# A change to a kernel

A Trainium2 kernel in raw Bass. Each change is traced through the code before it is run; then its result is given, and at the end why.

## The inputs

From the reference program:

~~~python
D_MODEL = 1024
BATCH = 1
SEQ = 2048
DEPTH = 1
CHUNK = 64
SSD_EXPAND = 2
SSD_INNER = SSD_EXPAND * D_MODEL
SSD_HEADDIM = 64
SSD_HEADS = SSD_INNER // SSD_HEADDIM
SSD_GROUPS = 4
SSD_STATE = 128
SSD_CONV = 4
SSD_CONV_DIM = SSD_INNER + 2 * SSD_GROUPS * SSD_STATE
DT_MIN = 0.001
DT_MAX = 0.1
SC_WIDTH = D_MODEL
SC_CONV = 3
N_BRANCHES = 2
_S0 = SSD_INNER
_S1 = _S0 + SSD_CONV_DIM
_S2 = _S1 + SSD_HEADS
_S3 = _S2 + SC_WIDTH
_S4 = _S3 + SC_WIDTH
_S5 = _S4 + SC_WIDTH
IN_DIM = _S5 + N_BRANCHES * D_MODEL
IN_SPLITS = (_S0, _S1, _S2, _S3, _S4, _S5)
N_EXPERTS = 32
TOP_K = 4
EXPERT_FF = D_MODEL
SWIGLU_LIMIT = 7.0
SWIGLU_ALPHA = 1.702
DN_ALPHA = (2.0 * DEPTH) ** 0.25
DN_BETA = (8.0 * DEPTH) ** -0.25
LN_EPS = 1e-5
RMS_EPS = 1e-5
N_ADA = 6
kernel_name = 'hybrid_ssd_shortconv_moe_deepnorm'
_drawn_inputs = setup_inputs
def setup_inputs(seed: int = 0) -> dict:
    key = jax.random.key(seed)
    ks = jax.random.split(key, 26)
    L, D = DEPTH, D_MODEL
    def nrm(k, shape, scale):
        return jax.random.normal(k, shape, jnp.float32) * scale
    dt0 = jnp.exp(jax.random.uniform(ks[7], (L, SSD_HEADS), jnp.float32,
                                     minval=math.log(DT_MIN), maxval=math.log(DT_MAX)))
    return {
        'x': nrm(ks[0], (BATCH, SEQ, D), 1.0),
        'c': nrm(ks[1], (BATCH, D), 1.0),
        'w_ada': nrm(ks[2], (L, D, N_ADA * D), D ** -0.5),
        'b_ada': nrm(ks[3], (L, N_ADA * D), 0.02),
        'w_in': nrm(ks[4], (L, D, IN_DIM), D ** -0.5),
        'conv_ssd_w': nrm(ks[5], (L, SSD_CONV, SSD_CONV_DIM), SSD_CONV ** -0.5),
        'conv_ssd_b': nrm(ks[6], (L, SSD_CONV_DIM), 0.02),
        'dt_bias': dt0 + jnp.log(-jnp.expm1(-dt0)),
        'a_log': jnp.log(jax.random.uniform(ks[8], (L, SSD_HEADS), jnp.float32, minval=1.0, maxval=16.0)),
        'd_skip': 1.0 + nrm(ks[9], (L, SSD_HEADS), 0.02),
        'ssd_norm_w': 1.0 + nrm(ks[10], (L, SSD_INNER), 0.02),
        'w_ssd_out': nrm(ks[11], (L, SSD_INNER, D), DN_BETA * SSD_INNER ** -0.5),
        'conv_short_w': nrm(ks[12], (L, SC_CONV, SC_WIDTH), SC_CONV ** -0.5),
        'w_short_out': nrm(ks[13], (L, SC_WIDTH, D), DN_BETA * SC_WIDTH ** -0.5),
        'b_gate': nrm(ks[14], (L, N_BRANCHES * D), 0.02),
        'w_o': nrm(ks[15], (L, D, D), DN_BETA * D ** -0.5),
        'ln1_g': 1.0 + nrm(ks[16], (L, D), 0.02),
        'ln1_b': nrm(ks[17], (L, D), 0.02),
        'w_router': nrm(ks[18], (L, D, N_EXPERTS), D ** -0.5),
        'b_router': nrm(ks[19], (L, N_EXPERTS), 0.01),
        'w_gu': nrm(ks[20], (L, N_EXPERTS, D, 2 * EXPERT_FF), D ** -0.5),
        'b_gu': nrm(ks[21], (L, N_EXPERTS, 2 * EXPERT_FF), 0.02),
        'w_down': nrm(ks[22], (L, N_EXPERTS, EXPERT_FF, D), DN_BETA * EXPERT_FF ** -0.5),
        'b_down': nrm(ks[23], (L, N_EXPERTS, D), 0.02),
        'ln2_g': 1.0 + nrm(ks[24], (L, D), 0.02),
        'ln2_b': nrm(ks[25], (L, D), 0.02),
    }
def setup_inputs(seed=0):
    import zlib
    import numpy as np
    out = dict(_drawn_inputs(seed))
    spreads = {}
    factors = {'conv_ssd_b': 8.0,
     'd_skip': 25.625,
     'ssd_norm_w': 24.592,
     'b_gate': 8.0,
     'b_router': 4.356,
     'b_gu': 8.0,
     'b_down': 8.0,
     'ln2_g': 8.285,
     'ln2_b': 8.033}
    for name, (base, spread) in spreads.items():
        noise = np.random.default_rng([zlib.crc32(name.encode()), seed]).standard_normal(out[name].shape)
        drawn = base * np.exp(spread * noise) if base else spread * noise
        out[name] = __import__('jax').numpy.asarray(drawn.astype(out[name].dtype))
    for name, factor in factors.items():
        out[name] = (out[name] * factor).astype(out[name].dtype)
    return out
~~~

## The kernel

This version passes the check below. Parts that the changes do not touch are left out, as marked.

~~~python
import math
from contextlib import ExitStack
import concourse.bass as bass
from concourse import mybir
F32 = mybir.dt.float32
F32R = mybir.dt.float32r
I32 = mybir.dt.int32
F16 = mybir.dt.float16
U32 = mybir.dt.uint32
ALU = mybir.AluOpType
ACT = mybir.ActivationFunctionType
AX = mybir.AxisListType
P = 128
D = 1024
SEQ = 2048
KD = D // P
TT = SEQ // P
INNER = 2 * D
HEADS = 32
HD = 64
GROUPS = 4
HG = HEADS // GROUPS
# ... lines 23 to 25 left out
EXPERTS = 32
TOPK = 4
# ... lines 28 to 39 left out
N_LATE = N_SC + N_GATE
ROW_XBC = 0
ROW_Z = ROW_XBC + N_XBC
# ... lines 43 to 50 stand in the diff
ADA_G1, ADA_SH2, ADA_SC2, ADA_G2 = range(4)
ADA_FIRST = 2 * D // BANK
PAD = 56
class Shared:
    pass
def wait(eng, sem, value):
    if isinstance(value, int) and value <= 0:
        return
    eng.wait_ge(sem, value)
def apart(eng, S):
    eng.sem_inc(S.passed, 1)
def pipeline(eng, n, unroll, stages):
# ... lines 63 to 66 left out
    def one(r):
        for s in range(unroll):
            for lag, fn in stages:
                q, slot = (s - lag) // unroll, (s - lag) % unroll
                if isinstance(r, int) and not 0 <= (r + q) * unroll + slot < n:
                    continue
                fn(r + q, slot)
# ... lines 74 to 85 left out
        self.eng, self.sem, self.n, self.k = eng, sem, 0, 0
# ... lines 87 to 95 left out
    def sb(name, shape, dt=F32):
        return ctx.enter_context(nc.sbuf_tensor(f"{phase}_{name}", shape, dt))
# ... lines 98 to 113 left out
        sb, ps = stack(ctx, nc, "mod")
# ... lines 115 to 117 left out
        self.psR = ps("row", [P, BANK])
# ... lines 119 to 140 left out
def project_bank(pe, S, w_hi, w_lo, h_hi, h_lo, b, ks=range(KD)):
# ... lines 142 to 146 left out
def front(nc, A, S, sem, sems, M, h_hi, h_lo):
    with ExitStack() as ctx:
        sb, ps = stack(ctx, nc, "nin")
        R = 4
# ... lines 151 to 158 left out
        w_in = sems("nin_w", NWA)
# ... lines 160 to 172 left out
        x_in = sems("nin_x", R)
# ... lines 174 to 181 left out
        with nc.Block() as block:
# ... lines 183 to 308 left out
            def _(act):
# ... lines 310 to 312 left out
                def modulate(t):
# ... lines 314 to 321 left out
                    act.copy(h_hi[:, :, t * P:(t + 1) * P], ht[t % 2][:]).then_inc(rounded, 1)
                def keep_heads(b):
# ... lines 324 to 326 left out
                    act.copy(M.heads[:, b * BANK:(b + 1) * BANK], M.psH[0:HEADS, :]).then_inc(M.heads_kept, 1)
# ... lines 328 to 330 left out
                for t in range(TT + 2):
# ... lines 332 to 335 left out
                    if t == 4:
                        act.wait_ge(S.dt_in, 48)
                        act.copy(M.dt_hi[:], S.dt_w).then_inc(dt_rounded, 1)
                        act.wait_ge(S.prj_in, 16)
                        act.copy(S.w_hi0[:], S.prj_w[:]).then_inc(S.w_rounded, 1)
# ... lines 341 to 347 left out
            def _(dve):
# ... lines 349 to 363 left out
                def low(t):
                    dve.wait_ge(rounded, t + 1)
                    cols = slice(t * P, (t + 1) * P)
                    dve.tensor_tensor(h_lo[:, :, cols], ht[t % 2][:], h_hi[:, :, cols].bitcast(F32),
                                      ALU.subtract).then_inc(split, 1)
# ... lines 369 to 384 left out
                for t in range(TT + 3):
# ... lines 386 to 391 left out
                    if t == 4:
                        dve.wait_ge(dt_rounded, 1)
                        dve.tensor_tensor(M.dt_lo[:], S.dt_w, M.dt_hi[:].bitcast(F32), ALU.subtract).then_inc(dt_split, 1)
                        dve.wait_ge(S.w_rounded, 1)
                        dve.tensor_tensor(S.w_lo0[:], S.prj_w[:], S.w_hi0[:].bitcast(F32), ALU.subtract).then_inc(S.w_split, 1)
# ... lines 397 to 401 left out
def decay(nc, A, S, sem, sems, M, h_hi, h_lo):
    with ExitStack() as ctx:
        sb, ps = stack(ctx, nc, "dec")
# ... lines 405 to 426 left out
        with nc.Block() as block:
            @block.tensor
            def _(pe):
                steps_of(pe, M, h_hi, h_lo, slice(SEQ - P, SEQ)).then_inc(heads_done, 1)
# ... lines 431 to 446 left out
            def _(act):
# ... lines 448 to 450 left out
                act.copy(acT[:, 3 * BANK:SEQ], M.psH[0:HEADS, :]).then_inc(heads_kept, 1)
# ... lines 452 to 457 left out
                for b in range(4):
                    act.wait_ge(turned, b + 1)
                    act.copy(acT[:, b * BANK:(b + 1) * BANK], psAT[b % 2][0:HEADS, :]).then_inc(copied, 1)
# ... lines 461 to 495 left out
def project(nc, A, S, sem, sems, h_hi, h_lo, first_psum, first_sbuf):
    with ExitStack() as ctx:
        sb, _ = stack(ctx, nc, "prj")
# ... lines 499 to 509 left out
        def round_w(act, n, s, free=None):
            act.wait_ge(w_in, 16 * n + 16)
            wait(act, *(free or (done, n - 1)))
            act.copy(w_hi[s][:], w[:]).then_inc(w_rounded, 1)
        def split_w(dve, n, s, free=None):
            dve.wait_ge(w_rounded, n + 1)
            wait(dve, *(free or (done, n - 1)))
            dve.tensor_tensor(w_lo[s][:], w[:], w_hi[s][:].bitcast(F32), ALU.subtract).then_inc(w_split, 1)
        whole_tiles(nc, A, S, sem, sems, h_hi, h_lo, w_hi, w_lo, gb, params, w_split, done, load_w, round_w, split_w)
        first_psum.close()
        first_sbuf.close()
        S.yo, S.late = S.kept("y", [P, 2, BANK]), S.kept("late", [P, 3, BANK])
        scan_tiles(nc, A, S, sem, sems, h_hi, h_lo, w_hi, w_lo, gb, w_split, done, load_w, round_w, split_w)
def whole_tiles(nc, A, S, sem, sems, h_hi, h_lo, w_hi, w_lo, gb, params, w_split, done, load_w, round_w, split_w):
    with ExitStack() as ctx:
        sb, ps = stack(ctx, nc, "prj")
# ... lines 526 to 533 left out
        stored = sems("prj_stored", 2)
# ... lines 535 to 556 left out
        with nc.Block() as block:
# ... lines 558 to 599 left out
            def _(act):
# ... lines 601 to 613 left out
                def z(n, i, s):
                    ahead(n, s)
                    act.wait_ge(stored[s], 8 * (Z_STORED + i - s))
                    if isinstance(i, int) and i == N_Z - 1:
                        for b in range(TB):
# ... lines 619 to 623 left out
                            act.dma_start(S.rows_d[(ROW_Z + i) * P:(ROW_Z + i + 1) * P, cols], ob[s][:, cols]).then_inc(last_stored, 16)
                        return
                    act.activation(ob[s][:], psP[s][:], ACT.Silu).then_inc(act_out, 1)
                def short(n, i, s, part):
                    ahead(n, part)
                    if part == 0:
                        act.wait_ge(drained, n)
                        act.copy(c_sb[:], psP[part][:]).then_inc(act_part, 1)
# ... lines 632 to 689 left out
            def _(pool):
                def store(m, s):
                    apart(pool, S)
                    pool.dma_start(S.rows_d[bass.ds(m * P, P), :], ob[s][:]).then_inc(stored[s], 16)
# ... lines 694 to 696 left out
                def z(n, i, s):
                    if isinstance(i, int) and i == N_Z - 1:
# ... lines 699 to 711 left out
def scan_tiles(nc, A, S, sem, sems, h_hi, h_lo, w_hi, w_lo, gb, w_split, done, load_w, round_w, split_w):
    with ExitStack() as ctx:
        sb, ps = stack(ctx, nc, "ssd")
        GT = HG * HD // P
        UNITS = GROUPS * TT
        TB = SEQ // BANK
        BANKS = N_LATE * TB
        STEPS = 3 * KD
        PER = BANKS * STEPS // UNITS
        HALF = PER // 2
        NOUT = 3
        NSUM = 3
        assert PER * UNITS == BANKS * STEPS
# ... lines 725 to 736 stand in the diff
        dsk = sb("d_skip", [P, INNER // P])
        psP = ps("p", [P, 2, BANK])
        psX = ps("x", [P, GT * P])
# ... lines 740 to 746 stand in the diff
                sem(f"ssd_{n}") for n in (
                    "d", "bank", "gate_kept", "q_kept", "turned", "x", "seg", "m", "ea", "b",
                    "l", "xdd", "cs", "xs", "y_done", "skipped", "decayed", "state", "y", "masked"))
        def place(u):
            return u // TT, u % TT
        def later(u):
            return u - u // TT
        def carried(u):
            return u + 1 - (u + 1) // TT
        def heads(t, u):
            g, c = place(u)
            return t[:, c * HEADS + g * HG:c * HEADS + (g + 1) * HG]
# ... lines 759 to 764 left out
        def bank_rows(B):
            n = B // TB
            row = ROW_Q + n // 3 if is_q(B) else ROW_GATE + n // 3 * 2 + n % 3
            return S.rows_d[row * P:(row + 1) * P, B % TB * BANK:(B % TB + 1) * BANK]
        def ended(u, early):
            return [B for B in range(BANKS) if (STEPS * (B + 1) - 1) // PER == u and ((STEPS * (B + 1) - 1) % PER < HALF) == early]
        def starts(u):
            return [n for n in range(1, N_LATE) if n * TB * STEPS // PER == u]
        with nc.Block() as block:
            @block.sync
            def _(sp):
                def load_x(u):
                    g, c = place(u)
# ... lines 778 to 782 left out
                    for dst, row in ((bT[s], ROW_XBC + N_Z + g), (cT[s], ROW_XBC + N_Z + GROUPS + g)):
                        sp.dma_start(dst[:], S.rows_d[row * P:(row + 1) * P, cols]).then_inc(xb_in[s], 16)
                    row = ROW_XBC + g * GT
                    sp.dma_start(xT[s][:], S.rows_d[row * P:(row + GT) * P, cols].rearrange("(a p) t -> p a t", p=P)).then_inc(xb_in[s], 16)
                def load_sums(u):
                    g, c = place(u)
                    first = (c * HEADS + g * HG) * P
                    wait(sp, y_done, u - NSUM + 1)
                    apart(sp, S)
                    sp.dma_start(cs[u % NSUM][:].rearrange("p h t -> p (h t)"),
# ... lines 793 to 802 stand in the diff
                    sp.dma_start(out[B % NOUT][:], bank_rows(B)).then_inc(v_in[B % NOUT], 16)
                load_sums(0)
                load_x(0)
                sp.dma_start(dsk[:], A["d_skipT"]).then_inc(d_in, 16)
                load_w(sp, N_WHOLE + 1)
# ... lines 808 to 814 stand in the diff
                    for B in ended(u + 1, True) + ended(u + 1, False):
                        if is_q(B):
# ... lines 817 to 822 stand in the diff
                apart(sp, S)
                for c, part in enumerate(S.brn_w):
                    sp.dma_start(part[:], A["w_branch_t"][0:P, c * KD * P:(c + 1) * KD * P].rearrange("p (k m) -> p k m", k=KD)
                                 ).then_inc(S.brn_w_in[c], 16)
            @block.tensor
            def _(pe):
# ... lines 829 to 842 left out
                    if i % STEPS == STEPS - 1:
                        ins.then_inc(bank_done, 1)
                def front(u):
# ... lines 846 to 852 stand in the diff
                    pe.transpose(psB[:, 0:P], bT[s][:], S.ident[:])
                    pe.matmul(psB[:, P:2 * P], bT[s][:], cT[s][:], start=True, stop=True).then_inc(turned, 1)
                def back(u):
                    s, (g, c) = u % 2, place(u)
# ... lines 857 to 859 left out
                    if c > 0:
                        pe.wait_ge(cs_ready, later(u))
                        pe.wait_ge(state_ready, carried(u - 1))
                    for h in range(HG):
                        rows, cols = slice(h % 2 * HD, (h % 2 + 1) * HD), slice(h // 2 * P, (h // 2 + 1) * P)
                        last = pe.matmul(psY[rows, cols], xd[s][:, h, :], m[s][:, h, :], start=True, stop=c == 0)
# ... lines 866 to 875 stand in the diff
                for u in range(UNITS + 1):
                    if u < UNITS:
                        front(u)
                    if u < UNITS:
# ... lines 880 to 883 left out
                    if 0 < u < UNITS:
# ... lines 885 to 887 left out
            def _(act):
                def decays(u):
                    s, r, (g, c) = u % 2, u % NSUM, place(u)
                    wait(act, y_done, u - 1)
                    act.wait_ge(sums_in[r], 16 * (u // NSUM + 1))
                    for h in range(HG):
                        col = c * HEADS + g * HG + h
                        last = act.activation(m[s][:, h, :], cs[r][:, h, :], ACT.Relu, scale=-1.0, bias=S.acum[:, col:col + 1])
                    last.then_inc(seg_ready, 1)
                    act.wait_ge(seg_ready, u + 1)
                    if c > 0:
                        act.activation(cs[r][:], cs[r][:], ACT.Exp).then_inc(ea_ready, 1)
# ... lines 900 to 907 stand in the diff
                    apart(act, S)
                    act.dma_start(S.y_d[g * GT * P:(g + 1) * GT * P, c * P:(c + 1) * P].rearrange("(a p) t -> p a t", p=P),
                                  yo[u % 2][:]).then_inc(y_out[u % 2], 16)
# ... lines 911 to 923 left out
                    act.dma_start(bank_rows(B), out[B % NOUT][:]).then_inc(bank_out[B % NOUT], 16)
                decays(0)
# ... lines 926 to 933 stand in the diff
                        round_w(act, N_WHOLE + 1, 1)
                    for n in starts(u - 1):
                        if n + 1 < N_LATE:
# ... lines 937 to 942 stand in the diff
                        keep_gate(B)
            @block.vector
            def _(dve):
                def front(u):
                    s = u % 2
                    dve.wait_ge(turned, u + 1)
# ... lines 949 to 955 stand in the diff
                    s = u % 2
                    dve.wait_ge(l_ready, u + 1)
                    dve.wait_ge(masked, u + 1)
                    dve.tensor_tensor(m[s][:], m[s][:], cbm[:].unsqueeze(1).to_broadcast([P, HG, P]), ALU.mult).then_inc(m_ready, 1)
                def back(u):
                    s, (g, c) = u % 2, place(u)
# ... lines 962 to 967 stand in the diff
                        dve.tensor_tensor(prev[:], prev[:], heads(S.chunk_decay, u).unsqueeze(2).to_broadcast([P, HG, HD]),
                                          ALU.mult).then_inc(decayed, 1)
# ... lines 970 to 977 stand in the diff
                        dve.wait_ge(v_in[B % NOUT], 16 * v_loads(B))
                        dve.tensor_tensor(out[B % NOUT][:], psP[:, B % 2, :], out[B % NOUT][:], ALU.mult).then_inc(q_kept, 1)
                for u in range(UNITS + 1):
                    if u < UNITS:
# ... lines 982 to 987 left out
                    for n in starts(u - 1):
                        if n + 1 < N_LATE:
# ... lines 990 to 995 stand in the diff
            def _(pool):
                pool.wait_ge(d_in, 16)
                for u in range(UNITS):
                    s, (g, c) = u % 2, place(u)
                    pool.wait_ge(xb_in[s], 48 * (u // 2 + 1))
                    if c > 0:
                        pool.wait_ge(ea_ready, later(u))
                        pool.tensor_tensor(cs[u % NSUM][:], cs[u % NSUM][:], cT[s][:].unsqueeze(1).to_broadcast([P, HG, P]), ALU.mult).then_inc(cs_ready, 1)
                    wait(pool, y_out[s], 16 * (u // 2))
                    pool.tensor_tensor(yo[s][:], xT[s][:], dsk[:, g * GT:(g + 1) * GT].unsqueeze(2).to_broadcast([P, GT, P]),
                                       ALU.mult).then_inc(xs_ready, 1)
                    if c < TT - 1:
# ... lines 1008 to 1014 stand in the diff
        KY, KQ = INNER // P, KD
        ITEMS = KY + KQ
        NU = D // P
        TB = SEQ // BANK
# ... lines 1019 to 1030 left out
        gates = [S.yo, S.late[:, 0:2, :]]
# ... lines 1032 to 1035 left out
        psB = [ps(f"b{i}", [P, BANK]) for i in range(2)]
        psQ = ps("squares", [P, BANK])
        raw_in, w_in, gates_in = sems("brn_raw", NRAW), S.brn_w_in, sems("brn_gates", 2)
# ... lines 1039 to 1043 left out
        def middle(eng, tb, fn):
# ... lines 1045 to 1050 left out
        with nc.Block() as block:
            @block.sync
            def _(sp):
# ... lines 1054 to 1060 left out
                def load_gates(u, n, s, tb):
                    wait(sp, combined, u - 1)
                    apart(sp, S)
                    for j, row in enumerate((ROW_GATE, ROW_GATE + NU)):
                        sp.dma_start(gates[s][:, j, :], S.rows_d[bass.ds((n + row) * P, P), tb * BANK:(tb + 1) * BANK]).then_inc(gates_in[s], 16)
# ... lines 1066 to 1125 left out
            def _(act):
                def round_w(u, n, s):
                    wait(act, unit_done, u - 1)
                    for c in range(W3):
                        act.wait_ge(w_in[c], 16 * u + 16)
                        act.copy(w_hi[s][:, c * KD:(c + 1) * KD, :], w[c][:]).then_inc(w_rounded, 1)
# ... lines 1132 to 1138 left out
                for tb in range(TB):
                    round_w(tb * NU, 0, 0)
                    for j in range(ITEMS):
# ... lines 1142 to 1150 left out
                        else:
                            act.copy(hi[:, j, :], raw[j % NRAW]).then_inc(rounded, 1)
# ... lines 1153 to 1167 left out
            def _(dve):
                def split_w(u, n, s):
                    for c in range(W3):
                        part = slice(c * KD, (c + 1) * KD)
                        dve.wait_ge(w_rounded, W3 * u + c + 1)
                        dve.tensor_tensor(w_lo[s][:, part, :], w[c][:], w_hi[s][:, part, :].bitcast(F32), ALU.subtract).then_inc(w_split, 1)
                def combine(u, n, s):
# ... lines 1175 to 1178 left out
                    dve.tensor_tensor(tb_[s][:], psB[s][:], gates[s][:, 1, :], ALU.mult).then_inc(part_b, 1)
# ... lines 1180 to 1193 left out
                def items(tb, js):
                    for j in js:
                        dve.wait_ge(rounded, tb * ITEMS + j + 1)
                        if j < KY:
                            dve.scalar_tensor_tensor(out=lo[:, j, :], in0=raw[j % NRAW], scalar=nw[:, j:j + 1],
                                                     in1=hi[:, j, :].bitcast(F32), op0=ALU.mult, op1=ALU.subtract).then_inc(low, 1)
                        else:
                            dve.tensor_tensor(lo[:, j, :], raw[j % NRAW], hi[:, j, :].bitcast(F32), ALU.subtract).then_inc(low, 1)
# ... lines 1202 to 1249 left out
def mix_out(nc, A, S, sem, sems):
    with ExitStack() as ctx:
        sb, ps = stack(ctx, nc, "mix")
# ... lines 1253 to 1262 left out
        R = 4
        C = 4
        def ring(name, shape, dt=F32):
            return [sb(f"{name}{i}", shape, dt) for i in range(R)]
# ... lines 1267 to 1284 left out
        x1_out, h_out = sems("mix_x1_out", R), sems("mix_h_out", R)
        x_in = sems("mix_x_in", R)
# ... lines 1287 to 1293 left out
        with nc.Block() as block:
            @block.sync
            def _(sp):
# ... lines 1297 to 1318 left out
                for t in range(2, TT):
                    if t == TT - BANK // P:
                        for part in S.mixin_out:
                            sp.wait_ge(part, 16 * (D // P * SEQ // BANK // 2 - 1))
# ... lines 1323 to 1328 left out
            def _(pool):
                pool.iota(iota_e[:], [[1, EXPERTS]], base=0, channel_multiplier=0, allow_small_or_imprecise_dtypes=True).then_inc(made, 1)
# ... lines 1331 to 1349 left out
            def _(act):
                def round_m(t):
                    act.wait_ge(t_in[t % 2], 16 * (t // 2 + 1))
                    wait(act, mixed, 2 * (t - 1))
                    act.copy(mt_hi[t % 2][:], mt[t % 2][:]).then_inc(m_rounded, 1)
# ... lines 1355 to 1360 left out
                def keep_h(t):
                    wait(act, routed, t - 1)
                    for half in range(2):
                        act.wait_ge(turned, 2 * t + half + 1)
                        act.copy(hT[t % 2][:, half * KH:(half + 1) * KH, :], psT[half][:]).then_inc(h_kept, 1)
# ... lines 1366 to 1445 left out
            def _(dve):
# ... lines 1447 to 1533 left out
                def weigh(t):
# ... lines 1535 to 1537 left out
                    dve.tensor_tensor(ranks[:], S.hot[:, t, :, :], psR[:, t * EXPERTS:(t + 1) * EXPERTS].unsqueeze(1).to_broadcast(
                        [P, TOPK, EXPERTS]), ALU.mult).then_inc(weighed, 1)
                def keep_rank(t):
                    dve.wait_ge(weighed, t + 1)
                    dve.tensor_reduce(S.rank[:, t * TOPK:(t + 1) * TOPK], ranks[:], AX.X, ALU.add).then_inc(rank_kept, 1)
                split_m(0)
                for k in range(KD):
                    dve.wait_ge(wo_rounded, k + 1)
                    dve.tensor_tensor(wo_lo[:, k, :], wo[k % NWO][:], wo_hi[:, k, :].bitcast(F32), ALU.subtract).then_inc(wo_split, 1)
                for t in range(TT + 4):
# ... lines 1548 to 1578 left out
                    if t == TT + 3:
                        dve.wait_ge(counted, 1)
                        dve.tensor_copy(S.count[:], psL[:, EXPERTS:2 * EXPERTS]).then_inc(counted, 1)
# ... lines 1582 to 1586 left out
def route(nc, A, S, sem, sems):
    with ExitStack() as ctx:
        sb, ps = stack(ctx, nc, "rt")
        E = EXPERTS
# ... lines 1591 to 1618 left out
        grown, masked = sb("grown", [P, TT, E]), sb("masked", [P, TT, E])
# ... lines 1620 to 1625 left out
        with nc.Block() as block:
            @block.gpsimd
            def _(pool):
# ... lines 1629 to 1631 left out
                pool.iota(col_of[:], [[1, MOE_COLS]], base=0, channel_multiplier=0, allow_small_or_imprecise_dtypes=True).then_inc(iotas, 1)
                pool.iota(spare[:], [[1, 1]], base=SEQ, channel_multiplier=1, allow_small_or_imprecise_dtypes=True).then_inc(iotas, 1)
            @block.tensor
            def _(pe):
                pe.wait_ge(owned, 1)
                pe.matmul(psE[:, 0:P], te_wide[:], S.ident[:], start=True, stop=True).then_inc(owners, 1)
                for j in range(J):
                    pe.wait_ge(token_picks, j // TOPK + 1)
# ... lines 1640 to 1664 left out
            def _(dve):
# ... lines 1666 to 1717 left out
                for g in range(G):
                    own = slice(g * W, (g + 1) * W)
                    dve.tensor_tensor(pick_flag[:, own, :], col_of[:].unsqueeze(1).to_broadcast([P, W, MOE_COLS]),
                                      slot_col[:, own].unsqueeze(2).to_broadcast([P, W, MOE_COLS]), ALU.is_equal).then_inc(flagged, 1)
# ... lines 1722 to 1750 left out
def experts(nc, A, S, sem, sems):
    with ExitStack() as ctx:
        sb, ps = stack(ctx, nc, "moe")
# ... lines 1754 to 1774 left out
        gu_in, dn_in = S.gu_in, sems("moe_dn_in", DL)
# ... lines 1776 to 1782 left out
        AHEAD = 3
        def tiles(eng, step):
            count = eng.value_load(S.tiles[0:1, 0:1], min_val=SEQ * TOPK // P, max_val=MOE_TILES)
            def at(r, lag, fn, *more):
                if isinstance(r, int) and r < lag:
                    return
                fn(r - lag, *more)
# ... lines 1790 to 1799 left out
        with nc.Block() as block:
# ... lines 1801 to 1841 left out
            def _(pe):
# ... lines 1843 to 1866 left out
                def down(i):
                    wait(pe, rows_kept, i)
                    pe.wait_ge(a_lo, i + 1)
                    for n in range(DN):
                        pe.wait_ge(dn_lo, DN * i + n + 1)
                        b = (GU + n) % NB
                        for j in range(2):
                            k = 2 * n + j
                            for m, (x, w) in enumerate(((aT_hi, w_hi), (aT_hi, w_lo), (aT_lo, w_hi))):
# ... lines 1876 to 1880 left out
                def step(at):
                    at(2, gate_up, range(0, 4))
                    at(3, turn_act)
                    at(2, gate_up, range(4, 8))
                    at(1, turn_h)
                    at(3, down)
                tiles(pe, step)
                last = end_tile(pe, 1)
                turn_act(last)
                down(last)
            @block.scalar
# ... lines 1892 to 1902 stand in the diff
                    if n % CHUNK == 0:
                        act.wait_ge(gu_in[n // CHUNK], 16 * (i + 1))
                    if n >= NB:
                        act.wait_ge(gu_used, GU * i + n - NB + 1)
                    elif isinstance(i, int) and i == 1:
                        act.wait_ge(gu_used, GU - NB + n + 1)
                    else:
                        wait(act, dn_used, DN * (i - 2) + n + 1)
                    act.copy(w_hi[n % NB][:], raw(w_gu, n)).then_inc(gu_hi, 1)
                def dn(i, units=range(DN), before=None):
                    for n in units:
# ... lines 1914 to 1919 left out
                        act.copy(w_hi[(GU + n) % NB][:], raw(w_dn, n)).then_inc(dn_hi, 1)
                def keep_act(i):
                    act.wait_ge(a_turned, i + 1)
                    wait(act, dn_used, DN * i)
                    act.copy(aT_hi[:], psT[:]).then_inc(a_hi, 1)
                def keep_h(i):
                    act.wait_ge(h_turned, i + 1)
                    wait(act, gu_used, GU * i)
                    act.copy(hT_hi[:], psT[:]).then_inc(h_hi, 1)
# ... lines 1929 to 1936 left out
                def step(at):
                    at(2, gu, range(0, 2))
                    at(3, sigmoid)
                    at(2, gu, range(2, 4))
                    at(4, keep_rows)
                    at(2, gu, range(4, 8))
                    at(3, keep_act)
                    at(3, dn)
                    at(1, gu_ahead)
                    at(1, keep_h)
# ... lines 1947 to 1953 left out
                keep_rows(last)
            @block.vector
# ... lines 1956 to 1968 stand in the diff
                def dn(i, units):
                    for n in units:
                        b = (GU + n) % NB
                        dve.wait_ge(dn_hi, DN * i + n + 1)
                        dve.tensor_tensor(w_lo[b][:], raw(w_dn, n), w_hi[b][:].bitcast(F32), ALU.subtract).then_inc(dn_lo, 1)
# ... lines 1974 to 1985 left out
                    dve.scalar_tensor_tensor(out=up[:], in0=gate[:], scalar=LIMIT, in1=up[:], op0=ALU.min, op1=ALU.mult).then_inc(gated, 1)
                def activate(i):
# ... lines 1988 to 1994 stand in the diff
                    dve.wait_ge(a_hi, i + 1)
                    dve.tensor_tensor(aT_lo[:], psT[:], aT_hi[:].bitcast(F32), ALU.subtract).then_inc(a_lo, 1)
                def step(at):
                    at(2, gu, range(0, 2))
                    at(3, activate)
# ... lines 2000 to 2008 stand in the diff
                last = end_tile(dve, 1)
                activate(last)
# ... lines 2011 to 2014 left out
            def _(sp):
                def fetch(i, loads):
# ... lines 2017 to 2020 left out
                    with sp.If(fresh > 0):
                        expert = sp.value_load(S.expert[0:1, bass.ds(i, 1)], min_val=0, max_val=EXPERTS - 1)
# ... lines 2023 to 2029 left out
                def fetch_gu(i):
                    if isinstance(i, int) and i == 0:
# ... lines 2032 to 2039 left out
                def step(at):
# ... lines 2041 to 2059 left out
def combine(nc, A, S, sem, sems, out):
    with ExitStack() as ctx:
        sb, ps = stack(ctx, nc, "fin")
        R = 6
        Y = 4
        B = 4
        def ring(name, n, shape, dt=F32):
            return [sb(f"{name}{i}", shape, dt) for i in range(n)]
        acc, yo = ring("acc", R, [P, D]), ring("y", Y, [P, D])
# ... lines 2069 to 2080 left out
        psB = [sums[:, i * D:(i + 1) * D] for i in range(B)]
# ... lines 2082 to 2085 left out
        row_in, stored = sems("fin_rows", R), sems("fin_stored", Y)
        with nc.Block() as block:
# ... lines 2088 to 2094 left out
            def _(sp):
# ... lines 2096 to 2099 left out
                for i in range(3):
                    sp.dma_start(b_dn[i * EXPERTS:(i + 1) * EXPERTS, :], A["b_down"]).then_inc(bdn_in, 16)
# ... lines 2102 to 2107 left out
            def _(pe):
# ... lines 2109 to 2113 left out
                for t in range(TT):
# ... lines 2115 to 2129 left out
                    for c in range(D // BANK):
                        cols = slice(c * BANK, (c + 1) * BANK)
                        pe.matmul(psB[t % B][:, cols], d_part[:, t * P:(t + 1) * P], b_part[:, cols], start=False, stop=True).then_inc(added, 1)
            @block.scalar
            def _(act):
# ... lines 2135 to 2137 left out
                def store(t):
                    act.wait_ge(ready, t + 1)
                    apart(act, S)
                    act.dma_start(out[t * P:(t + 1) * P, :], yo[t % Y][:]).then_inc(stored[t % Y], 16)
                act.wait_ge(turned, 1)
                act.copy(d_high[:], psT).then_inc(dense_high, 1)
                act.wait_ge(bdn_gated, 1)
                act.copy(b_high[:], b_dn[:]).then_inc(bdn_high, 1)
                act.wait_ge(dense_high, 1)
                act.copy(d_part[0:2 * EXPERTS, :], d_high[0:2 * EXPERTS, :].bitcast(F32)).then_inc(dense_ready, 1)
                act.wait_ge(bdn_high, 1)
                act.copy(b_part[0:EXPERTS, :], b_high[0:EXPERTS, :].bitcast(F32)).then_inc(bdn_ready, 1)
                act.copy(b_part[2 * EXPERTS:E3, :], b_high[2 * EXPERTS:E3, :].bitcast(F32)).then_inc(bdn_ready, 1)
# ... lines 2151 to 2158 left out
            def _(dve):
                def blend(t):
                    s = t % Y
                    for half in range(2):
                        dve.wait_ge(added, 2 * t + half + 1)
                        dve.bn_stats(st[s][:, half, :], psB[t % B][:, half * BANK:(half + 1) * BANK]).then_inc(halves, 1)
# ... lines 2165 to 2178 left out
                for i in range(3):
                    dve.tensor_copy(dense3[:, :, i, :], S.dense[:].rearrange("p (t e) -> p t e", e=EXPERTS)).then_inc(copied, 1)
# ... lines 2181 to 2186 left out
                dve.tensor_tensor(d_part[low, :], psT[low, :], d_high[low, :].bitcast(F32), ALU.subtract).then_inc(dense_ready, 1)
                dve.wait_ge(bdn_high, 1)
                dve.wait_ge(bdn_gated, 1)
                dve.tensor_tensor(b_part[mid, :], b_dn[mid, :], b_high[mid, :].bitcast(F32), ALU.subtract).then_inc(bdn_ready, 1)
# ... lines 2191 to 2195 left out
def build(nc, A, out):
    with ExitStack() as top:
        in_use = []
        def sem(name):
            in_use.append(nc.alloc_semaphore(name=name))
            return in_use[-1]
# ... lines 2202 to 2205 left out
        def sems(name, n):
            return [sem(f"{name}{i}") for i in range(n)]
        def dram(name, shape, dt=F32):
            return nc.dram_tensor(name, shape, dt).ap()
        S = Shared()
        S.passed = nc.alloc_semaphore(name="passed")
        S.ada_d = dram("ada_scratch", (1, 4 * D))
        S.rows_d = dram("rows_scratch", (N_ROWS * P, SEQ))
        S.sums_d = dram("sums_scratch", (1, TT * HEADS * P))
        S.y_d = dram("y_scratch", (INNER, SEQ))
        S.mixin_d = dram("mixin_scratch", (D, SEQ))
        S.x1_d = dram("x1_scratch", (SEQ, D))
        S.h2_d = dram("h2_scratch", (SEQ, D))
        S.b_gu_d = dram("b_gu_scratch", (EXPERTS, 2 * FF))
        S.sum_d = dram("sum_scratch", (SEQ + P, D))
        S.dense_d = dram("dense_scratch", (SEQ * EXPERTS, 1))
        sb, _ = stack(top, nc, "keep")
        S.ident = sb("ident", [P, P])
        S.tri = sb("tri", [P, P])
        S.ones = sb("ones", [P, P])
        S.eps = sb("eps", [P, 1])
        S.bank_stores, S.y_stores = N_LATE * SEQ // BANK // 3, GROUPS * TT // 2
        S.y_out, S.bank_out, S.brn_w_in = ([nc.alloc_semaphore(name=f"{name}{i}") for i in range(n)]
                                           for name, n in (("y_out", 2), ("bank_out", 3), ("brn_w", 3)))
# ... lines 2230 to 2233 left out
        S.prj_w = kept("w0", [P, KD, P])
        S.brn_w, S.w0 = [S.prj_w], []
# ... lines 2236 to 2238 left out
        S.w_hi0, S.w_lo0 = S.w0
        with ExitStack() as ctx:
# ... lines 2241 to 2247 left out
            with ExitStack() as hctx:
# ... lines 2249 to 2263 left out
                with ExitStack() as dctx:
                    M = Rows(dctx, nc, S, sem)
                    front(nc, A, S, sem, sems, M, h_hi, h_lo)
                    decay(nc, A, S, sem, sems, M, h_hi, h_lo)
                project(nc, A, S, sem, sems, h_hi, h_lo, first_psum, first_sbuf)
        release_semaphores()
        sb, _ = stack(top, nc, "keep")
        S.probs = sb("probs", [P, TT * TOPK])
        S.logits = sb("logits", [P, TT * EXPERTS])
        S.dense = S.logits
        S.slot_token = sb("slot_token", [P, MOE_COLS], I32)
        S.slot_home = sb("slot_home", [P, MOE_COLS], I32)
        S.slot_prob = sb("slot_prob", [P, MOE_COLS], I32)
        S.expert = sb("expert", [P, MOE_COLS], I32)
        S.fresh = sb("fresh", [P, MOE_COLS], I32)
        S.tiles = sb("tiles", [P, 3], I32)
        with ExitStack() as mctx:
            sb, _ = stack(mctx, nc, "mix")
            S.wo, S.m = [sb(f"wo{i}", [P, D]) for i in range(4)], [sb(f"m{i}", [P, KD, P]) for i in range(2)]
            S.ta, S.mixin_out = [sb(f"out{i}", [P, BANK]) for i in range(2)], sems("brn_stored", 2)
            S.last_out = sem("brn_last_stored")
            S.wo_in, S.m_in = sems("mix_wo", 4), sems("mix_in", 2)
            in_use.extend(S.y_out + S.bank_out + S.brn_w_in)
            branches(nc, A, S, sem, sems)
# ... lines 2288 to 2292 left out
            mix_out(nc, A, S, sem, sems)
        S.spent = in_use[:]
        in_use.clear()
        sb, _ = stack(top, nc, "keep")
        S.w_gu = [sb(f"w_gu{c}", [P, D * 2 * FF // GU_ROWS]) for c in range(GU_ROWS // P)]
        S.gu_in, S.x1_in = sems("gu_in", len(S.w_gu)), sems("x1_in", len(S.w_gu))
        S.b_gu, S.xs, S.rows, S.home_i = sb("b_gu", [P, 2 * FF]), sb("xs", [P, D]), sb("rows", [P, D]), sb("home_i", [P, 1], I32)
        S.dense_out, S.stored, S.last_in = sem("dense_out"), sem("moe_stored"), sem("last_in")
        S.rows_of = lambda t: S.w_gu[t // 4][:, t % 4 * D:(t % 4 + 1) * D]
        route(nc, A, S, sem, sems)
        routing.close()
        experts(nc, A, S, sem, sems)
        combine(nc, A, S, sem, sems, out)
# ... lines 2306 to 2367 left out
~~~

## The check

Each version is built for the chip and then run in the instruction-level simulator with its race detector on. The run must end, and the outputs must be finite and agree with the reference within bounds. A version can fail by a data race, a semaphore race, a deadlock, NaN or inf, wrong values, a read of memory that it has not written, or a refusal by the build. The simulator fills memory that was never written with NaN and refuses most reads of bytes that still belong to an earlier tile.

## Change 1, to the kernel above

~~~diff
--- before.py
+++ after.py
@@ -43,8 +43,8 @@
 ROW_Q = ROW_Z + N_Z
 ROW_GATE = ROW_Q + N_SC
 N_ROWS = ROW_GATE + N_GATE
-MOE_TILES = SEQ * TOPK // P + EXPERTS
-MOE_COLS = MOE_TILES + 4
+MOE_TILES = SEQ * TOPK // P + EXPERTS - 1
+MOE_COLS = MOE_TILES + 5
 GU_ROWS = D * 2 * FF // 4096
 DN_ROWS = FF * D // 4096
 SH1, SC1 = 0, KD
@@ -725,12 +725,14 @@
         def ring(name, n, shape, dt=F32):
             return [sb(f"{name}{i}", shape, dt) for i in range(n)]
         out = [S.late[:, i, :] for i in range(NOUT)]
-        xT, zT = ring("xT", 2, [P, GT, P]), ring("zT", 2, [P, GT, P])
+        xT, zT = ring("xT", 2, [P, GT, P]), sb("zT", [P, GT, P])
         bT, cT = ring("bT", 2, [P, P]), ring("cT", 2, [P, P])
         cs = ring("cs", NSUM, [P, HG, P])
         m = ring("m", 2, [P, HG, P])
-        xd, xdd = ring("xd", 2, [P, HG, HD]), sb("xdd", [P, HG, HD])
-        b_tok = ring("b", 2, [P, P])
+        xd, xdd_hi = ring("xd", 2, [P, HG, HD]), sb("xdd_hi", [P, HG, HD], F32R)
+        at = -(-nc.sbuf_base // 32) * 32
+        xdd, xdd_lo = sb("xdd", [P, HG, HD]), nc.alloc_sbuf_tensor_at("ssd_xdd_lo", [P, HG, HD], F32R, offset=at)
+        b_hi, b_lo = sb("b_hi", [P, P], F32R), sb("b_lo", [P, P], F32R)
         cbm = sb("cbm", [P, P])
         yo = [S.yo[:, i, :].rearrange("p (a t) -> p a t", a=GT) for i in range(2)]
         prev = sb("state", [P, HG, HD])
@@ -740,7 +742,8 @@
         psB = ps("b", [P, BANK])
         psY = ps("y", [P, GT * P])
         psS = ps("s", [P, HG * HD])
-        xb_in, z_in, sums_in = sems("ssd_xb_in", 2), sems("ssd_z_in", 2), sems("ssd_sums_in", NSUM)
+        xb_in, z_in, sums_in = sems("ssd_xb_in", 2), sem("ssd_z_in"), sems("ssd_sums_in", NSUM)
+        b_low, xdd_made, xdd_rounded = (sem(f"ssd_{n}") for n in ("b_low", "xdd_made", "xdd_rounded"))
         v_in, bank_out, y_out = sems("ssd_v_in", NOUT), S.bank_out, S.y_out
         d_in, bank_done, gate_kept, q_kept, turned, x_ready, seg_ready, m_ready, ea_ready, b_ready, \
             l_ready, xdd_ready, cs_ready, xs_ready, y_done, skipped, decayed, state_ready, y_ready, masked = (
@@ -793,10 +796,10 @@
                                  S.sums_d[0, first:first + HG * P].partition_broadcast(P)).then_inc(sums_in[u % NSUM], 16)
                 def load_z(u):
                     g, c = place(u)
-                    wait(sp, y_ready, u - 1)
+                    wait(sp, y_ready, u)
                     apart(sp, S)
                     row = ROW_Z + g * GT
-                    sp.dma_start(zT[u % 2][:], S.rows_d[row * P:(row + GT) * P, c * P:(c + 1) * P].rearrange("(a p) t -> p a t", p=P)).then_inc(z_in[u % 2], 16)
+                    sp.dma_start(zT[:], S.rows_d[row * P:(row + GT) * P, c * P:(c + 1) * P].rearrange("(a p) t -> p a t", p=P)).then_inc(z_in, 16)
                 def load_v(B):
                     wait(sp, bank_out[B % NOUT], 16 * (B // NOUT))
                     apart(sp, S)
@@ -808,7 +811,6 @@
                 load_sums(1)
                 load_x(1)
                 for u in range(UNITS):
-                    load_z(u)
                     for n in starts(u):
                         if n + 1 < N_LATE:
                             load_w(sp, N_WHOLE + n + 1)
@@ -817,6 +819,8 @@
                             load_v(B)
                     if u + 2 < UNITS:
                         load_x(u + 2)
+                    load_z(u)
+                    if u + 2 < UNITS:
                         load_sums(u + 2)
                 sp.wait_ge(bank_done, (N_LATE - 1) * TB)
                 sp.wait_ge(w_split, N_WHOLE + N_LATE)
@@ -846,7 +850,7 @@
                     s = u % 2
                     pe.wait_ge(xb_in[s], 48 * (u // 2 + 1))
                     wait(pe, x_ready, u)
-                    wait(pe, b_ready, u)
+                    wait(pe, b_low, u)
                     wait(pe, masked, u)
                     for a in range(GT):
                         pe.transpose(psX[:, a * P:(a + 1) * P], xT[s][:, a, :], S.ident[:])
@@ -866,10 +870,11 @@
                         if c > 0:
                             last = pe.matmul(psY[rows, cols], prev[:, h, :], cs[u % NSUM][:, h, :], start=False, stop=True)
                     if c < TT - 1:
-                        pe.wait_ge(b_ready, u + 1)
+                        pe.wait_ge(b_low, u + 1)
                         pe.wait_ge(xdd_ready, carried(u))
                         wait(pe, state_ready, carried(u - 1))
-                        last = pe.matmul(psS[:], b_tok[s][:], xdd[:].rearrange("p h d -> p (h d)"), start=True, stop=True)
+                        for n, (b, x) in enumerate(((b_hi, xdd_hi), (b_hi, xdd_lo), (b_lo, xdd_hi))):
+                            last = pe.matmul(psS[:], b[:], x[:].rearrange("p h d -> p (h d)"), start=n == 0, stop=n == 2)
                     last.then_inc(y_done, 1)
                 for i in range(HALF):
                     bank_step(i)
@@ -900,8 +905,14 @@
                     act.activation(m[s][:], m[s][:], ACT.Exp, scale=-1.0).then_inc(l_ready, 1)
                 def keep_b(u):
                     act.wait_ge(turned, u + 1)
-                    wait(act, y_done, u - 1)
-                    act.copy(b_tok[u % 2][:], psB[:, 0:P]).then_inc(b_ready, 1)
+                    wait(act, y_done, u)
+                    wait(act, b_low, u)
+                    act.wait_ge(masked, u + 1)
+                    act.copy(b_hi[:], psB[:, 0:P]).then_inc(b_ready, 1)
+                def round_xdd(u):
+                    if place(u)[1] < TT - 1:
+                        act.wait_ge(xdd_made, carried(u))
+                        act.copy(xdd_hi[:], xdd[:]).then_inc(xdd_rounded, 1)
                 def store_y(u):
                     g, c = place(u)
                     act.wait_ge(y_ready, u + 1)
@@ -926,8 +937,6 @@
                 for u in range(UNITS + 2):
                     if u > 1:
                         store_y(u - 2)
-                    if u < UNITS:
-                        keep_b(u)
                     for B in ended(u - 1, True) + ended(u - 1, False):
                         store_bank(B)
                     if u == 0:
@@ -937,6 +946,9 @@
                             round_w(act, N_WHOLE + n + 1, (n + 1) % 2, (bank_done, n * TB))
                     for B in ended(u, True):
                         keep_gate(B)
+                    if u < UNITS:
+                        keep_b(u)
+                        round_xdd(u)
                     if u + 1 < UNITS:
                         decays(u + 1)
                     for B in ended(u, False):
@@ -949,7 +961,6 @@
                     wait(dve, y_done, u - 1)
                     dve.tensor_tensor(xd[s][:], psX[:].rearrange("p (h d) -> p h d", h=HG),
                                       heads(S.dt, u).unsqueeze(2).to_broadcast([P, HG, HD]), ALU.mult).then_inc(x_ready, 1)
-                    dve.wait_ge(b_ready, u + 1)
                     wait(dve, m_ready, u)
                     dve.tensor_tensor(cbm[:], psB[:, P:2 * P], S.tri[:], ALU.mult).then_inc(masked, 1)
                 def decayed_scores(u):
@@ -962,6 +973,8 @@
                     dve.wait_ge(y_done, u + 1)
                     dve.wait_ge(xs_ready, u + 1)
                     dve.tensor_tensor(yo[s][:], psY[:].rearrange("p (a t) -> p a t", a=GT), yo[s][:], ALU.add).then_inc(skipped, 1)
+                    if u + 1 < UNITS:
+                        low_b(u + 1)
                     if c == 0:
                         dve.tensor_copy(prev[:], psS[:].rearrange("p (h d) -> p h d", h=HG)).then_inc(state_ready, 1)
                     elif c < TT - 1:
@@ -970,8 +983,15 @@
                         dve.wait_ge(decayed, u - g * 2)
                         dve.tensor_tensor(prev[:], psS[:].rearrange("p (h d) -> p h d", h=HG), prev[:], ALU.add).then_inc(state_ready, 1)
                     dve.wait_ge(skipped, u + 1)
-                    dve.wait_ge(z_in[s], 16 * (u // 2 + 1))
-                    dve.tensor_tensor(yo[s][:], yo[s][:], zT[s][:], ALU.mult).then_inc(y_ready, 1)
+                    dve.wait_ge(z_in, 16 * (u + 1))
+                    dve.tensor_tensor(yo[s][:], yo[s][:], zT[:], ALU.mult).then_inc(y_ready, 1)
+                def low_b(u):
+                    dve.wait_ge(b_ready, u + 1)
+                    dve.tensor_tensor(b_lo[:], psB[:, 0:P], b_hi[:].bitcast(F32), ALU.subtract).then_inc(b_low, 1)
+                def low_xdd(u):
+                    if place(u)[1] < TT - 1:
+                        dve.wait_ge(xdd_rounded, carried(u))
+                        dve.tensor_tensor(xdd_lo[:], xdd[:], xdd_hi[:].bitcast(F32), ALU.subtract).then_inc(xdd_ready, 1)
                 def keep_q(B):
                     if is_q(B):
                         dve.wait_ge(bank_done, B + 1)
@@ -990,6 +1010,10 @@
                             split_w(dve, N_WHOLE + n + 1, (n + 1) % 2, (bank_done, n * TB))
                     if u > 0:
                         back(u - 1)
+                    if u == 0:
+                        low_b(0)
+                    if u < UNITS:
+                        low_xdd(u)
                     for B in ended(u, False):
                         keep_q(B)
             @block.gpsimd
@@ -1008,7 +1032,7 @@
                         pool.wait_ge(x_ready, u + 1)
                         wait(pool, y_done, u)
                         pool.tensor_tensor(xdd[:], xd[s][:], heads(S.decay, u).unsqueeze(2).to_broadcast([P, HG, HD]),
-                                           ALU.mult).then_inc(xdd_ready, 1)
+                                           ALU.mult).then_inc(xdd_made, 1)
 def branches(nc, A, S, sem, sems):
     with ExitStack() as ctx:
         sb, ps = stack(ctx, nc, "brn")
@@ -1892,11 +1916,11 @@
             def _(act):
                 def gu(i, units):
                     for n in units:
-                        if isinstance(i, int) and i == 0 and n < AHEAD:
+                        if isinstance(i, int) and i < 2 and n < AHEAD:
                             continue
                         gu_unit(i, n)
                 def gu_ahead(i):
-                    if isinstance(i, int) and i == 0:
+                    if isinstance(i, int) and i < 2:
                         for n in range(AHEAD):
                             gu_unit(i, n)
                 def gu_unit(i, n):
@@ -1956,13 +1980,19 @@
             def _(dve):
                 def gu(i, units):
                     for n in units:
-                        if isinstance(i, int) and i == 0 and n < AHEAD:
+                        if isinstance(i, int) and i < 2 and n < AHEAD:
                             continue
                         gu_unit(i, n)
                 def gu_ahead(i):
                     if isinstance(i, int) and i == 0:
                         for n in range(AHEAD):
                             gu_unit(i, n)
+                def second(i, fn, *more):
+                    if isinstance(i, int) and i == 1:
+                        fn(i, *more)
+                def second_ahead(i, units):
+                    for n in units:
+                        gu_unit(i, n)
                 def gu_unit(i, n):
                     dve.wait_ge(gu_hi, GU * i + n + 1)
                     dve.tensor_tensor(w_lo[n % NB][:], raw(w_gu, n), w_hi[n % NB][:].bitcast(F32), ALU.subtract).then_inc(gu_lo, 1)
@@ -1988,7 +2018,9 @@
                     dve.wait_ge(sig_done, i + 1)
                     dve.wait_ge(gated, i + 1)
                     dve.scalar_tensor_tensor(out=up[:], in0=gate[:], scalar=SIG_AT_LIMIT, in1=up[:], op0=ALU.min, op1=ALU.mult).then_inc(act_ready, 1)
-                def low_h(i):
+                def low_h(i, early=False):
+                    if isinstance(i, int) and i == 1 and not early:
+                        return
                     dve.wait_ge(h_hi, i + 1)
                     dve.tensor_tensor(hT_lo[:], psT[:], hT_hi[:].bitcast(F32), ALU.subtract).then_inc(h_lo, 1)
                 def low_act(i):
@@ -2000,9 +2032,12 @@
                     at(2, gu, range(2, 8))
                     at(3, low_act)
                     at(3, dn, range(0, 3))
+                    at(1, second, second_ahead, range(0, 2))
                     at(2, add_bias)
+                    at(1, second, low_h, True)
                     at(3, dn, range(3, 4))
                     at(2, gate_up)
+                    at(1, second, second_ahead, range(2, AHEAD))
                     at(1, gu_ahead)
                     at(1, low_h)
                 tiles(dve, step)
~~~

### Trace

1. Hunks in order.
 - `MOE_TILES` 96 to 95, `MOE_COLS` still 100.
 - `zT` becomes one buffer. `b_tok` becomes `b_hi`/`b_lo`. `xdd_hi` is new, and `xdd_lo` is placed at `at`.
 - `z_in` is single; `b_low`, `xdd_made`, `xdd_rounded` are new.
 - SP: `load_z` waits for `y_ready` u and moves after `load_x(u + 2)`.
 - PE: `front` and `back` wait on `b_low`; three F32R matmuls go into `psS`.
 - ACT: `keep_b` has new waits and moves after the early `keep_gate`; `round_xdd` is added.
 - DVE: the `b_ready` wait leaves `front`; `low_b` and `low_xdd` are added; `z_in` counts change.
 - Pool: increments `xdd_made`.
 - Experts: ACT and DVE take units 0 to 2 of tile 1 one step early, and `low_h(1)` moves up.

2. Is 95 tiles enough? 8192 picks over 32 experts give at most (8192 + 32*127)/128 = 95.75, so 95 whole tiles. Table width remains 95 + 5 = 100. Closed by the arithmetic.

3. Where does `xdd_lo` lie? `at` rounds `nc.sbuf_base` up to 32 after `xdd_hi` is allocated. The tuple then evaluates `sb("xdd", ...)` first, so with 32-byte aligned allocation `xdd` starts at `at` and `xdd_lo` is the same 2048 bytes. The helper `sb` passes no alignment of its own. Growth is +2048 (`xdd_hi`) and -2048 (one `zT`), with `b` unchanged, so no sum is needed.

4. Does the alias lose data? For unit u:
 - Pool writes `xdd` after `wait(pool, y_done, u)`, when `back(u-1)` has read `xdd_lo`.
 - ACT reads it after `xdd_made` and writes `xdd_hi`.
 - DVE subtracts in place after `xdd_rounded`.
 - PE reads after `xdd_ready`.
 The DVE input and output are the same addresses, element for element. The Trainium skill gives `tensor_tensor` no 2-port mode, so no half-offset overlap arises. Every reader of `xdd` is before the overwrite.

5. Counts of the carried chain. `carried(0)`=1, `carried(14)`=15, `carried(16)`=16, `carried(62)`=63-3=60. Pool, `round_xdd` and `low_xdd` all skip c=15, giving 15 increments per group and 60 in all. `xdd_hi` is overwritten at u only after `xdd_made`, hence after `y_done` u; DVE's older read of it preceded `xdd_ready`, hence that PE work. Closed.

6. `psB` is one bank. Could ACT and DVE read it together? DVE computes `cbm` after `turned`; ACT's copy has `act.wait_ge(masked, u + 1)`; DVE's `low_b` waits `b_ready` u+1; PE's next `front(u+1)` waits `b_low` u+1 and `masked` u+1. The order PE, DVE, ACT, DVE, PE is complete, so the removed `b_ready` wait is replaced by the reverse edge.

7. `b_hi` and `b_lo` have one slot. `keep_b(u)` waits `y_done` u (PE finished `back(u-1)`) and `b_low` u (DVE read the old `b_hi`). `low_b(u)` sits in `back(u-1)` after its `y_done` u wait. For u=0 it is called explicitly. First PE use, `back(0)`, waits `b_low` 1. Every byte is written before the read. `b_low` reaches 64.

8. Is there a cycle? Trip u=5:
 - PE `front(5)` needs `b_low` 5, made by `low_b(4)` in DVE trip 4.
 - PE `back(4)` needs `b_low` 5 and `xdd_ready` 5, from `low_xdd(4)` in trip 4; `state_ready` 4, from `back(3)` in trip 4.
 - `y_done` 5 then frees ACT `keep_b(5)`, whose `masked` 6 comes from DVE `front(5)`, ahead of DVE `back(4)`.
 - DVE `low_b(5)` follows `b_ready` 6, and `round_xdd(5)` needs Pool's trip 5, which needs `y_done` 5 and `x_ready` 6.
 `decays(6)` comes after these, and `m` for unit 6 is first needed in trip 6. The c=15 and c=0 trips only drop waits. No cycle.

9. Early `keep_gate` now precedes `keep_b`. PER = 96*24/64 = 36, HALF = 18. The bank loop's placement in PE is partly left out. Nothing in `back(u-1)` or the bank steps shown needs `keep_b(u)`, so either placement lets `bank_done` arrive. `ended(0, True)` is empty, since bank 0 ends at step 23.

10. `zT`: `load_z(u)` waits `y_ready` u, so DVE's multiply of u-1 has read the buffer, and that multiply waited for 16*u. Two loads never share the semaphore in flight, which meets the Trainium skill's DMA warning on shared semaphores. SP trip 5 blocks until DVE `back(4)`, which needs z(4) from trip 4. Sums for unit 6 and x for unit 6 were issued in trip 4. `load_v` for banks ending in unit 6 waits for B-3, ended by unit 4 and stored early in ACT trip 5. `load_x`'s own waits are left out; its known buffer users (transposes, Pool products) need no z(u). Last trip 63 waits `y_ready` 63, from DVE trip 63. Closed on the printed lines.

11. `psS` matmuls: `start` only at n=0, `stop` at n=2, 512 fp32 columns in one bank, alone there. By the Trainium skill's PSUM page the first clears the bits and the others add. All operands are F32R in SBUF, written as F32R by ACT or DVE. hi*hi + hi*lo + lo*hi drops only lo*lo. `psS` reuse is held by `state_ready`. `low_b` placed between DVE operations does not touch `prev` or `psS`.

12. Experts. Slot rule: tile 1's wait is `GU - NB + n + 1`, naming unit 8-NB+n; it fits the slot when NB divides 8, and the `dn` formula fits NB=4. At step 2 ACT does units 3 to 7 of tile 0, then units 0 to 2 of tile 1 awaiting `gu_used` 5, 6, 7, then `keep_h(1)` awaiting `gu_used` 8. PE's step 2 runs all of `gate_up(0)` first, then `turn_h(1)`, so those arrive. `dn(0)` starts only in step 3, after.

13. DVE step 2: units 3 to 7, then units 0, 1 of tile 1 (`gu_hi` 10), `add_bias(0)`, `low_h(1, True)` on `h_hi` 2, `gate_up(0)`, unit 2. ACT reaches `keep_h(1)` without needing DVE's later work. `hT_lo` is free since `h_hi` 2 followed `gu_used` 8. The later `low_h(1)` returns, so `h_lo` is counted once; `gu_lo` goes 0..7, 8, 9, 10, then step 3 skips n<3.

14. Could weight fetch for tile 1 be stuck? SP lines are left out. Previously `gu(1)` preceded `dn(0)` on both engines too, so that fetch cannot await `dn(0)`. Whether steps 2 and 3 are static is also left out; the existing `i == 1` branch for `gu` shows step 3 is.

15. Weighing: no fault appears on a printed line. The riskiest new access is DVE's in-place write of `xdd_lo` over `xdd`, closed by `act.copy(...).then_inc(xdd_rounded, 1)` before it and Pool's `wait(pool, y_done, u)` after. Residual doubt lies in the fixed-offset allocation and left-out SP waits. The forecast is a pass.

Verdict before the run: it passes the check (chance of passing: 80 in 100).

### Result

The version passed the check. It also gave the right result on a Trainium2 chip.

## Why change 1 passed

A near version failed with a data race:

~~~text
PsumBankConflict: PSUM bank conflict (core 0): Activation READ(ssd_ps_b) and the earlier DVE READ(ssd_ps_b) both use PSUM bank 3, partitions 0-31, and nothing orders them: the earlier instruction is DVE instruction #280 and engine Activation is only synchronized with DVE instructions through #278.
Prior Instruction I-10313 : DVE TensorTensor out=[dt.float32@ssd_cbm_set:[[128, 128], [1, 128]]] in=[dt.float32@ssd_ps_b_set+128:[[512, 128], [1, 128]], dt.float32@keep_tri_set:[[128, 128], [1, 128]]] op=AluOpType.mult  update:S[ssd_masked]++1
[cut]
~~~

From that version to this one:

~~~diff
--- before.py
+++ after.py
@@ -908,4 +908,5 @@
                     wait(act, y_done, u)
                     wait(act, b_low, u)
+                    act.wait_ge(masked, u + 1)
                     act.copy(b_hi[:], psB[:, 0:P]).then_inc(b_ready, 1)
                 def round_xdd(u):
~~~

The easiest place to break was the PSUM bank of `psB`. ACT copies columns 0 to 127 in `keep_b`, while DVE reads columns 128 to 255 for `cbm`. Both wait for `turned`, so that count releases them together. Before the change, `dve.wait_ge(b_ready, u + 1)` in DVE `front` put DVE's read after ACT's. The change deletes it and holds the pair the other way round: `act.wait_ge(masked, u + 1)` before `act.copy(b_hi[:], psB[:, 0:P])`.

The near version lacks exactly that wait. Its message names the pair: an Activation read of `ssd_ps_b`, and DVE #280, the `ssd_cbm` multiply that increments `ssd_masked`, with Activation synchronized only through #278. The columns are disjoint, but the bank is shared.

The deciding rule is that two engines may not use one PSUM bank and quadrant at once, reads included. The message applies it and the PSUM skill page states it. That page measured ScalarE reads against VectorE reads on trn2, with error 1004 and mostly wrong data.

The rest of the order holds too. `low_b` waits `b_ready`, and PE's next `front` waits `b_low` and `masked`. `low_b` sits in `back(u-1)`, after DVE's `front(u)`, so the new wait closes no cycle.

The trace in hindsight. The forecast was right. Step 6 decided it: it named the ACT and DVE reads of one bank, quoted the `masked` wait and saw that it replaces the removed `b_ready` wait. Step 15 ranked the in-place `xdd_lo` write as riskier, while the near version failed at the pair of step 6. The pass settles, for the simulator, the alias of step 3 and that no cycle arises. Steps 9, 10, 12 and 14 rested partly on left-out lines: the PE bank loop, the waits of `load_x`, the value of `NB`, and the weight fetch. The chip run gave the right result as well.

To carry over. When a change deletes a wait between two engines that read one PSUM bank, check that an edge in one direction or the other still orders them, even if both only read and their columns are disjoint. Then check that the new direction closes no cycle.
